# A change to a kernel

A Trainium2 kernel in raw Bass. Each change is traced through the code before it is run; then its result is given, and at the end why.

## The inputs

From the reference program:

~~~python
D_MODEL = 1024
BATCH = 1
SEQ = 512
DEPTH = 1
N_META = 16
HEAD_DIM = 64
N_HEADS = 8
N_KV_HEADS = 2
Q_PER_KV = N_HEADS // N_KV_HEADS
ATTN_W = N_HEADS * HEAD_DIM
KV_W = N_KV_HEADS * HEAD_DIM
F_GROUPS = 8
F_GROUP_DIM = 64
F_W = F_GROUPS * F_GROUP_DIM
MIX_W = ATTN_W + F_W
IN_W = ATTN_W + 2 * KV_W + F_W
WINDOW = 128
BLOCK = 128
D_FF = 2816
ALIBI_MAX = 8.0
EPS = 1e-6
NEG = -1e30
kernel_name = "hybrid_swa_fnet_macaron_encoder"
_drawn_inputs = setup_inputs
def setup_inputs(seed: int = 0) -> dict:
    key = jax.random.key(seed)
    ks = jax.random.split(key, 24)
    f32 = jnp.float32
    def nrm(k, shape, scale):
        return jax.random.normal(k, shape, f32) * scale
    def gain(k, n):
        return 1.0 + 0.05 * jax.random.normal(k, (n,), f32)
    return {
        "x": jax.random.normal(ks[0], (BATCH, SEQ, D_MODEL), f32),
        "meta_tokens": nrm(ks[1], (N_META, D_MODEL), 1.0),
        "ffn1_norm": gain(ks[2], D_MODEL),
        "ffn1_w_gate": nrm(ks[3], (D_MODEL, D_FF), D_MODEL ** -0.5),
        "ffn1_w_up": nrm(ks[4], (D_MODEL, D_FF), D_MODEL ** -0.5),
        "ffn1_w_down": nrm(ks[5], (D_FF, D_MODEL), D_FF ** -0.5),
        "mix_norm": gain(ks[6], D_MODEL),
        "w_in": nrm(ks[7], (D_MODEL, IN_W), D_MODEL ** -0.5),
        "q_norm": gain(ks[8], HEAD_DIM),
        "k_norm": gain(ks[9], HEAD_DIM),
        "sink": nrm(ks[10], (N_HEADS,), 0.5),
        "attn_out_norm": gain(ks[11], ATTN_W),
        "fourier_out_norm": gain(ks[12], F_W),
        "w_out": nrm(ks[13], (MIX_W, D_MODEL), MIX_W ** -0.5),
        "ffn2_norm": gain(ks[14], D_MODEL),
        "ffn2_w_gate": nrm(ks[15], (D_MODEL, D_FF), D_MODEL ** -0.5),
        "ffn2_w_up": nrm(ks[16], (D_MODEL, D_FF), D_MODEL ** -0.5),
        "ffn2_w_down": nrm(ks[17], (D_FF, D_MODEL), D_FF ** -0.5),
        "final_norm": gain(ks[18], D_MODEL),
    }
def setup_inputs(seed=0):
    import zlib
    import numpy as np
    out = dict(_drawn_inputs(seed))
    spreads = {}
    factors = {'q_norm': 2.879, 'ffn2_norm': 3.946, 'sink': 5.015}
    for name, (base, spread) in spreads.items():
        noise = np.random.default_rng([zlib.crc32(name.encode()), seed]).standard_normal(out[name].shape)
        drawn = base * np.exp(spread * noise) if base else spread * noise
        out[name] = __import__('jax').numpy.asarray(drawn.astype(out[name].dtype))
    for name, factor in factors.items():
        out[name] = (out[name] * factor).astype(out[name].dtype)
    return out
~~~

## The kernel

This version passes the check below. Parts that the changes do not touch are left out, as marked.

~~~python
from contextlib import ExitStack
import numpy as np
import concourse.bass as bass
from concourse import mybir
F32 = mybir.dt.float32
F32R = mybir.dt.float32r
ALU = mybir.AluOpType
ACT = mybir.ActivationFunctionType
AX_X = mybir.AxisListType.X
P = 128
D_MODEL, SEQ, N_META = 1024, 512, 16
L = SEQ + N_META
HEAD_DIM, N_HEADS, N_KV = 64, 8, 2
GROUP = N_HEADS // N_KV
# ... lines 15 to 18 left out
IN_W = ATTN_W + 2 * KV_W + F_W
# ... lines 20 to 23 left out
KD = D_MODEL // P
KF = D_FF // P
NB = SEQ // P
HALF = L // 2
X_PARTS = 4
X_COLS = D_MODEL // X_PARTS
RING = 4
SLOT = 8
# ... lines 32 to 34 left out
U_IN = U_FFN1_B + 4 * KD
U_OUT = U_IN + IN_W // P
U_FFN2_A = U_OUT + KD
U_FFN2_B = U_FFN2_A + 2 * KF
IN_ORDER = ["k", "v", "q0", "q1", "f0", "q2", "q3", "f1", "f2", "f3"]
V_AT = IN_ORDER.index("v")
NORMS = ["k"] + [f"q{j}" for j in range(GROUP)]
# ... lines 42 to 60 left out
def constant_tables():
# ... lines 62 to 64 left out
    square = np.concatenate([ident, ones, pair], axis=1)
# ... lines 66 to 112 left out
        self.n, self.first, self.spans, self.tokens = n, first, spans, sum(w for _, w in spans)
        self.unit_a, self.unit_b = unit_a, unit_b
        self.gate_bank, self.up_bank, self.down_bank = gate_bank, up_bank, down_bank
        self.s = sems
def build(nc, t, out):
    with ExitStack() as ctx:
# ... lines 119 to 136 left out
        square = persist("square", [P, 3, P])
# ... lines 138 to 154 left out
        raw = [persist(f"raw{s}", [P, SLOT, P]) for s in range(RING)]
        w_hi = [persist(f"w_hi{s}", [P, SLOT, P], F32R) for s in range(RING)]
        w_lo = [persist(f"w_lo{s}", [P, SLOT, P], F32R) for s in range(RING)]
# ... lines 158 to 205 left out
        ident, ones, pair_ones = square[:, 0, :], square[:, 1, :], square[:, 2, :]
        def sem(name):
# ... lines 208 to 214 stand in the diff
        constants_ready = sem("constants_ready")
        x_turned, x_copied = sem("x_turned"), sem("x_copied")
# ... lines 217 to 227 left out
        waves_done, sine_copied, waves_read = sem("waves_done"), sem("sine_copied"), sem("waves_read")
# ... lines 229 to 237 left out
        attn_sq_ready, attn_sq_summed, gained_ready = sem("attn_sq_ready"), sem("attn_sq_summed"), sem("gained_ready")
# ... lines 239 to 245 left out
        def count(i, k0, k1=0):
            return k0 if i is None else i * k1 + k0
        def need(eng, semaphore, value):
            if not isinstance(value, int) or value > 0:
                eng.wait_ge(semaphore, value)
        FFN = [Ffn(0, 0, [(0, HALF), (HALF, HALF)], U_FFN1_A, U_FFN1_B, [0, 4], [2, 6], [0, 2], ffns[0]),
# ... lines 252 to 257 left out
        HALVES = FFN[0].spans
# ... lines 259 to 266 left out
        def _(sp):
            def raw_slot(n, i=None, per=0):
                need(sp, split_ready, count(i, n + 1 - RING, per))
                return raw[n % RING], raw_landed[n % RING]
# ... lines 271 to 283 stand in the diff
                        src = w_down.rearrange("(k p) n -> p k n", p=P)[:, f0:f0 + n, bass.ds(count(i, k0 * P, k1 * P), P)]
# ... lines 285 to 300 stand in the diff
                if name[0] == "q":
                    for g in range(N_KV):
                        c = (g * GROUP + int(name[1])) * HEAD_DIM
                        sp.dma_start(slot[:, :, g * HEAD_DIM:(g + 1) * HEAD_DIM], w_in[:, :, c:c + HEAD_DIM]).then_inc(landed, 16)
                else:
                    c = ATTN_W + 2 * KV_W + P * int(name[1]) if name[0] == "f" else {"k": ATTN_W, "v": ATTN_W + KV_W}[name]
                    sp.dma_start(slot[:], w_in[:, :, c:c + P]).then_inc(landed, 16)
            for d in range(KD):
                slot, landed = raw_slot(U_OUT + d)
                cols = slice(d * P, (d + 1) * P)
                sp.dma_start(slot[:, 0:4, :], t["w_out"][ATTN_W:, cols].rearrange("(k p) n -> p k n", p=P)).then_inc(landed, 16)
                for g in range(N_KV):
# ... lines 313 to 324 stand in the diff
        def landed_count(n):
            return 16 * sum(transfers(m) for m in range(n % RING, n + 1, RING))
        @block.gpsimd
        def _(pool):
            with nc.allow_non_contiguous_dma(reason="gains by feature: a few KB"):
                for n, name in enumerate(("mix_norm", "ffn2_norm")):
                    pool.dma_start(gains[:, n + 1, :], t[name].rearrange("(k p) -> p k", p=P)).then_inc(small_landed, 16)
                pool.dma_start(out_gain[:, 1, :], t["fourier_out_norm"].rearrange("(k p) -> p k", p=P)).then_inc(small_landed, 16)
                for g in range(N_KV):
                    rows = slice(g * HEAD_DIM, (g + 1) * HEAD_DIM)
                    width_g = GROUP * HEAD_DIM
                    pool.dma_start(out_gain[rows, 0, :], t["attn_out_norm"][g * width_g:(g + 1) * width_g].rearrange(
                        "(j p) -> p j", p=HEAD_DIM)).then_inc(small_landed, 16)
                    pool.dma_start(qk_gain[rows, 0:1], t["q_norm"].rearrange("(p a) -> p a", a=1)).then_inc(small_landed, 16)
                    pool.dma_start(qk_gain[rows, 1:2], t["k_norm"].rearrange("(p a) -> p a", a=1)).then_inc(small_landed, 16)
                pool.dma_start(sinks[:], t["sink"].rearrange("(a h) -> a h", a=1).to_broadcast([P, N_HEADS])).then_inc(small_landed, 16)
# ... lines 341 to 349 left out
            def fourier_lo(c):
                pool.wait_ge(mix_f_hi_ready, c + 1)
                nc.gpsimd.tensor_tensor(mix_f_lo[:, c, :], f_out[:, c, :], mix_f_hi[:, c, :].bitcast(F32),
                                        ALU.subtract).then_inc(mix_f_ready, 1)
            def mix_low(b):
                pool.wait_ge(mix_a_hi_ready, b + 1)
                cols = slice(b * P, (b + 1) * P)
                nc.gpsimd.tensor_tensor(mix_a_lo[:, :, cols], attn_gained[:], mix_a_hi[:, :, cols].bitcast(F32),
                                        ALU.subtract).then_inc(mix_a_ready, 1)
            def split_lo(n):
                pool.wait_ge(hi_ready, n + 1)
                slot = n % RING
                nc.gpsimd.tensor_tensor(w_lo[slot][:], raw[slot][:], w_hi[slot][:].bitcast(F32), ALU.subtract).then_inc(split_ready, 1)
            pool.wait_ge(fsq_ready, 4)
            for c in range(4):
# ... lines 365 to 379 stand in the diff
                total, squares = rstd[:, 0:SEQ], scratch_a[k % 2][:, 0:SEQ]
                if k == 0:
                    nc.gpsimd.tensor_copy(total, squares).then_inc(s.sq_added, 1)
                else:
                    pool.wait_ge(s.sq_added, k)
                    nc.gpsimd.tensor_tensor(total, total, squares, ALU.add).then_inc(s.sq_added, 1)
# ... lines 386 to 389 left out
        def _(act):
            def split_hi(n, tiles, i=None, per=0):
                act.wait_ge(raw_landed[n % RING], count(i, landed_count(n), 16 * per // RING))
                need(act, unit_used, count(i, n + 1 - RING, per))
                nc.scalar.activation(w_hi[n % RING][:, 0:tiles, :], raw[n % RING][:, 0:tiles, :], ACT.Copy).then_inc(hi_ready, 1)
            def gained_hi(norm, ready, k, k1, i, first, spans):
# ... lines 396 to 398 left out
                if norm and k:
                    act.wait_ge(s.sq_added, count(i, k, k1))
                act.wait_ge(ready, count(i, k + 1, k1))
# ... lines 402 to 405 left out
                nc.scalar.activation(scratch_a[k % 2][:, 0:n], xT[:, chunk, first:first + n], ACT.Square).then_inc(s.sq, 1)
# ... lines 407 to 411 left out
            def ffn(f, at_first, at_second):
                s = f.s
                def finish_a(parity, k0, k1, i):
                    act.wait_ge(s.gate_scaled, count(i, k0 + 1, k1))
                    a = scratch_a[parity][:, 0:f.tokens]
                    nc.scalar.activation(a, a, ACT.Silu).then_inc(s.silu_ready, 1)
                    act.wait_ge(s.act_ready, count(i, k0 + 1, k1))
                    nc.scalar.activation(h_hi[:, count(i, k0, k1), 0:f.tokens], scratch_b[parity][:, 0:f.tokens],
                                         ACT.Copy).then_inc(s.h_hi_ready, 1)
                def step_a(parity, k0, k1, i):
                    if k0 == 0:
                        at_first()
                        return
                    if k0 >= 2 or k0 == 1 and f.n == 1:
                        split_hi(f.unit_a + 2 * k0, KD, i, 2 * k1)
                        split_hi(f.unit_a + 2 * k0 + 1, KD, i, 2 * k1)
                    if k0 == 1:
                        at_second()
                    finish_a(1 - parity, k0 - 1, k1, i)
                def finish_b(k0, k1, i):
                    if f.n == 0:
                        gained_hi(1, s.x_updated, k0, k1, i, 0, HALVES)
                    else:
                        act.wait_ge(s.turned, count(i, k0 + 1, k1))
                        for b in range(NB):
                            last = nc.scalar.activation(scratch_a[k0 % 2][:, b * P:(b + 1) * P], ps[:, 6 + k0 % 2, b * P:(b + 1) * P],
                                                        ACT.Square, accum_out=row_sums[:, b, bass.ds(count(i, k0, k1), 1)])
                        last.then_inc(sums_ready, 1)
                def step_b(parity, k0, k1, i):
                    for j, (_, n) in enumerate(DOWN_UNITS):
                        if j == 3:
                            if k0 == 0:
                                finish_a(1, KF - 1, 0, None)
                                nc.scalar.activation(table_load[:], eps[:], ACT.Sqrt)
                            else:
                                finish_b(k0 - 1, k1, i)
                        split_hi(f.unit_b + 4 * k0 + j, n, i, 4 * k1)
                pairs(act, KF, step_a)
                if f.n == 0:
                    act.wait_ge(small_landed, 16 * SMALL)
                pairs(act, KD, step_b)
# ... lines 453 to 456 left out
            nc.scalar.activation(table_load[:], eps[:], ACT.Silu)
            def start():
# ... lines 459 to 466 stand in the diff
                                     accum_out=token_rstd[0:N_META, NB:NB + 1]).then_inc(rows_squared, 1)
                for part in range(X_PARTS):
                    act.wait_ge(x_landed[part], 16)
                for k in range(2, KD):
# ... lines 471 to 476 left out
                    elif b == NB:
# ... lines 478 to 480 left out
                split_hi(FFN[0].unit_a + 2, KD)
                split_hi(FFN[0].unit_a + 3, KD)
            def copy_first_rstd():
                act.wait_ge(rstd_spread, 1)
                nc.scalar.activation(rstd[:, N_META:L], ps[:, 7, :], ACT.Copy)
                nc.scalar.activation(rstd[:, 0:N_META], ps[:, 6, 0:N_META], ACT.Copy).then_inc(norms[0].rstd, 1)
            ffn(FFN[0], start, copy_first_rstd)
            def in_finish(e):
                name = IN_ORDER[e]
                a, b = scratch_a[e % 2], scratch_b[e % 2]
                if name[0] == "f":
                    act.wait_ge(in_read, e + 1)
                    nc.scalar.activation(f_hi[:, int(name[1]), :], b[:], ACT.Copy).then_inc(f_hi_ready, 1)
                elif name != "v":
                    act.wait_ge(in_read, e + 1)
                    nc.scalar.activation(a[:], b[:], ACT.Square).then_inc(qk_sq_ready, 1)
            def v_high():
                act.wait_ge(v_turned, 1)
                act.wait_ge(fills_ready, FILLS)
                for g in range(N_KV):
                    dims = slice(g * HEAD_DIM, (g + 1) * HEAD_DIM)
                    nc.scalar.activation(v_hi[:, g, 1:, dims], ps[:, 6, :].rearrange("p (a n) -> p a n", a=NB)[:, :, dims],
                                         ACT.Copy).then_inc(v_hi_ready, 1)
                    nc.scalar.activation(v_hi[0:N_META, g, 0, dims], ps[0:N_META, 7, dims], ACT.Copy).then_inc(v_hi_ready, 1)
# ... lines 505 to 509 left out
            def qk_hi(n):
                act.wait_ge(qk_normed, n + 1)
                if n == 0:
                    for g in range(N_KV):
                        for at in range(2):
                            nc.scalar.activation(k_hi[at * HEAD_DIM:(at + 1) * HEAD_DIM, g, :],
                                                 k_rows[g * HEAD_DIM:(g + 1) * HEAD_DIM, :], ACT.Copy).then_inc(qk_hi_ready, 1)
                else:
                    b = scratch_b[norm_chunk(n) % 2]
                    for g in range(N_KV):
                        rows = slice(g * HEAD_DIM, (g + 1) * HEAD_DIM)
                        nc.scalar.activation(q_stack[rows, g * GROUP + n - 1, :], b[rows, N_META:L], ACT.Copy).then_inc(qk_hi_ready, 1)
            split_hi(U_IN, KD)
            for j in range(len(IN_ORDER)):
                if j + 1 < len(IN_ORDER) and j:
                    split_hi(U_IN + j + 1, KD)
                if j == 0:
                    gained_hi(1, ffns[0].x_updated, KD - 1, 0, None, 0, HALVES)
# ... lines 528 to 541 stand in the diff
                    act.wait_ge(waves_done, c - 1)
                bank = 3 * (c % 2)
                nc.scalar.activation(z_hi[c % 2][:, 1:, :].rearrange("p a n -> p (a n)"), ps[:, bank:bank + 2, :].rearrange("p a n -> p (a n)"),
                                     ACT.Copy).then_inc(z_hi_ready, 1)
                nc.scalar.activation(z_hi[c % 2][0:N_META, 0, :], ps[0:N_META, bank + 2, 0:2 * P], ACT.Copy).then_inc(z_hi_ready, 1)
            def copy_sine(c):
                act.wait_ge(waves_done, c + 1)
                if c >= 2:
                    act.wait_ge(waves_read, c - 1)
                nc.scalar.activation(scratch_b[c % 2][:, 0:HALF], ps[:, 7, 0:HALF], ACT.Copy).then_inc(sine_copied, 1)
            def square_f(c):
                act.wait_ge(waves_read, c + 1)
# ... lines 554 to 559 stand in the diff
            copy_sine(1)
            square_f(0)
            z_split(3)
            copy_sine(2)
            square_f(1)
            def exps(s, half):
                b, g = STEPS[s]
                n = 2 * s + half
                act.wait_ge(shift_ready, n + 1)
                for h in range(2):
                    head = g * GROUP + 2 * half + h
                    nc.scalar.activation(sink_exp[:, n, h:h + 1], neg_max[:, n, h:h + 1], ACT.Exp, bias=sinks[:, head:head + 1]).then_inc(exp_done, 1)
                need(act, pt_done, SEG_BASE[s - 1] if s >= 2 else 0)
                for h in range(2):
                    nc.scalar.activation(probs[s % 2][:, 2 * half + h, 0:SCORE_W[b]], ps[:, 2 * half + h, 0:SCORE_W[b]], ACT.Exp,
                                         bias=neg_max[:, n, h:h + 1], scale=HEAD_DIM ** -0.5,
                                         accum_out=prob_sums[:, n, h:h + 1]).then_inc(exp_done, 1)
            def scale_last(s):
# ... lines 578 to 580 left out
                nc.scalar.activation(p, p, ACT.Copy, scale=inv_den[:, n, 1:2]).then_inc(last_head_scaled, 1)
            def probs_hi(s, j):
# ... lines 583 to 585 left out
                need(act, pv_used, m - 1)
                nc.scalar.activation(pt_hi[m % 2][0:keys].rearrange("p a n -> p (a n)"), ps[0:keys, 4 + m % 2, :], ACT.Copy).then_inc(pt_hi_ready, 1)
            def square_attn(b):
                act.wait_ge(pv_used, SEG_BASE[2 * b + 2])
                need(act, attn_sq_summed, b)
                nc.scalar.activation(attn_sq[:].rearrange("p a n -> p (a n)"), ps[:, 6, :], ACT.Square).then_inc(attn_sq_ready, 1)
            def mix_hi(b):
                act.wait_ge(gained_ready, b + 1)
                nc.scalar.activation(mix_a_hi[:, :, b * P:(b + 1) * P], attn_gained[:], ACT.Copy).then_inc(mix_a_hi_ready, 1)
            def fourier_hi(c):
                act.wait_ge(f_gained, c + 1)
                nc.scalar.activation(mix_f_hi[:, c, :], f_out[:, c, :], ACT.Copy).then_inc(mix_f_hi_ready, 1)
            exps(0, 0)
# ... lines 599 to 606 stand in the diff
                if g == 0 and b > 0:
                    square_attn(b - 1)
                probs_hi(s, 0)
                probs_hi(s, 1)
                if s + 1 < len(STEPS):
                    exps(s + 1, 0)
# ... lines 613 to 622 stand in the diff
                    exps(s + 1, 1)
                    scale_last(s + 1)
            square_attn(NB - 1)
            mix_hi(NB - 1)
            for d in range(KD):
                if d:
                    split_hi(U_OUT + OUT_AHEAD + d - 1, KD)
# ... lines 630 to 634 left out
                else:
                    gained_hi(2, x_mixed, d - 1, 0, None, N_META, FFN[1].spans)
            def second_norm():
                gained_hi(2, x_mixed, KD - 1, 0, None, N_META, FFN[1].spans)
# ... lines 639 to 647 left out
            for b in range(1, NB, 2):
                nc.scalar.activation(y_rows[:, b, :], y_rows[:, b, :], ACT.Copy, scale=row_rstd[:, b:b + 1]).then_inc(odd_rows_scaled, 1)
        @block.vector
        def _(dve):
            def split_lo(n, tiles, i=None, per=0):
                dve.wait_ge(hi_ready, count(i, n + 1, per))
                s = n % RING
                nc.vector.tensor_tensor(w_lo[s][:, 0:tiles, :], raw[s][:, 0:tiles, :], w_hi[s][:, 0:tiles, :].bitcast(F32),
                                        ALU.subtract).then_inc(split_ready, 1)
            def gained_lo(norm, k, k1, i, first, n):
                chunk = count(i, k, k1)
                dve.wait_ge(norms[norm].hi, count(i, k + 1, k1))
                nc.vector.scalar_tensor_tensor(xg_lo[:, chunk, 0:n], xT[:, chunk, first:first + n], gains[:, norm, bass.ds(chunk, 1)],
                                               xg_hi[:, chunk, 0:n].bitcast(F32), ALU.mult, ALU.subtract).then_inc(norms[norm].ready, 1)
            def add_squares(norm, k, k1, i, n):
                s = norms[norm]
                dve.wait_ge(s.sq, count(i, k + 1, k1))
# ... lines 665 to 667 left out
                dve.wait_ge(s.sq_added, count(i, k, k1))
# ... lines 669 to 680 left out
            def start():
# ... lines 682 to 686 left out
                    nc.vector.tensor_copy(xT[:, k, N_META:L], ps[:, 4 + k % 4, :]).then_inc(x_copied, 1)
                copy(0)
# ... lines 689 to 696 stand in the diff
                    gained_lo(0, k, 0, None, 0, L)
                    if k + 2 < KD:
                        copy(k + 2)
                first_diag()
            def ffn(f, at_first, at_second):
                s = f.s
                r = like(rstd[:, 0:f.tokens], f.spans)
                def scale_gate(parity, k0, k1, i):
                    dve.wait_ge(unit_used, count(i, f.unit_a + 2 * k0 + 1, 2 * k1))
                    nc.vector.tensor_tensor(like(scratch_a[parity][:, 0:f.tokens], f.spans), banks(f.gate_bank[parity], f.spans), r,
                                            ALU.mult).then_inc(s.gate_scaled, 1)
                def finish_a(parity, k0, k1, i):
                    a, b = scratch_a[parity][:, 0:f.tokens], scratch_b[parity][:, 0:f.tokens]
                    dve.wait_ge(unit_used, count(i, f.unit_a + 2 * k0 + 2, 2 * k1))
                    nc.vector.tensor_tensor(like(b, f.spans), banks(f.up_bank[parity], f.spans), r, ALU.mult).then_inc(s.up_scaled, 1)
                    dve.wait_ge(s.up_scaled, count(i, k0 + 1, k1))
                    dve.wait_ge(s.silu_ready, count(i, k0 + 1, k1))
                    nc.vector.tensor_tensor(b, b, a, ALU.mult).then_inc(s.act_ready, 1)
                    dve.wait_ge(s.h_hi_ready, count(i, k0 + 1, k1))
                    chunk = count(i, k0, k1)
                    nc.vector.tensor_tensor(h_lo[:, chunk, 0:f.tokens], b, h_hi[:, chunk, 0:f.tokens].bitcast(F32),
                                            ALU.subtract).then_inc(s.h_ready, 1)
# ... lines 719 to 730 left out
                def finish_b(parity, k0, k1, i):
                    chunk = count(i, k0, k1)
                    x = xT[:, chunk, f.first:L]
                    dve.wait_ge(unit_used, count(i, f.unit_b + 4 * k0 + 4, 4 * k1))
# ... lines 735 to 769 left out
            def in_finish(e):
                b = scratch_b[e % 2]
                dve.wait_ge(unit_used, U_IN + e + 1)
                if e >= 2:
                    name = IN_ORDER[e - 2]
                    if name[0] == "q":
                        done, value = qk_ready, 4 + 2 * NORMS.index(name)
                    else:
                        done, value = {"k": (qk_normed, 1), "v": (v_turned, 1), "f": (f_ready, int(name[-1]) + 1 if name[0] == "f" else 0)}[name[0]]
                    dve.wait_ge(done, value)
                nc.vector.tensor_tensor(like(b[:], HALVES), banks(IN_BANKS[e % 3], HALVES), like(rstd[:], HALVES), ALU.mult).then_inc(in_read, 1)
            def f_low(e):
                c = int(IN_ORDER[e][1])
                dve.wait_ge(f_hi_ready, c + 1)
                nc.vector.tensor_tensor(f_lo[:, c, :], scratch_b[e % 2][:], f_hi[:, c, :].bitcast(F32), ALU.subtract).then_inc(f_ready, 1)
            def v_low():
                dve.wait_ge(v_hi_ready, 2 * N_KV)
                for g in range(N_KV):
                    dims = slice(g * HEAD_DIM, (g + 1) * HEAD_DIM)
                    nc.vector.tensor_tensor(v_lo[:, g, 1:, dims], ps[:, 6, :].rearrange("p (a n) -> p a n", a=NB)[:, :, dims],
                                            v_hi[:, g, 1:, dims].bitcast(F32), ALU.subtract).then_inc(v_ready, 1)
                    nc.vector.tensor_tensor(v_lo[0:N_META, g, 0, dims], ps[0:N_META, 7, dims],
                                            v_hi[0:N_META, g, 0, dims].bitcast(F32), ALU.subtract).then_inc(v_ready, 1)
# ... lines 793 to 804 left out
            def qk_low(n):
                if n == 0:
                    for g in range(N_KV):
                        rows = slice(g * HEAD_DIM, (g + 1) * HEAD_DIM)
                        dve.wait_ge(qk_hi_ready, 2 * g + 2)
                        for at in range(2):
                            nc.vector.tensor_tensor(k_lo[at * HEAD_DIM:(at + 1) * HEAD_DIM, g, :], k_rows[rows, :],
                                                    k_hi[rows, g, :].bitcast(F32), ALU.subtract).then_inc(qk_ready, 1)
                else:
                    b = scratch_b[norm_chunk(n) % 2]
                    for g in range(N_KV):
                        rows, other = slice(g * HEAD_DIM, (g + 1) * HEAD_DIM), slice((1 - g) * HEAD_DIM, (2 - g) * HEAD_DIM)
                        dve.wait_ge(qk_hi_ready, 4 + 2 * (n - 1) + g + 1)
                        nc.vector.tensor_tensor(q_stack[other, g * GROUP + n - 1, :], b[rows, N_META:L],
                                                q_stack[rows, g * GROUP + n - 1, :].bitcast(F32), ALU.subtract).then_inc(qk_ready, 1)
            split_lo(U_IN, KD)
            for j in range(len(IN_ORDER)):
                if j == 0:
                    finish_b(1, KD - 1, 0, None)
# ... lines 824 to 842 stand in the diff
                nc.vector.tensor_tensor(z_lo[c % 2][:, 1:, :].rearrange("p a n -> p (a n)"), ps[:, bank:bank + 2, :].rearrange("p a n -> p (a n)"),
                                        z_hi[c % 2][:, 1:, :].rearrange("p a n -> p (a n)").bitcast(F32), ALU.subtract).then_inc(z_ready, 1)
                nc.vector.tensor_tensor(z_lo[c % 2][0:N_META, 0, :], ps[0:N_META, bank + 2, 0:2 * P],
                                        z_hi[c % 2][0:N_META, 0, :].bitcast(F32), ALU.subtract).then_inc(z_ready, 1)
            def waves(c):
# ... lines 848 to 850 left out
                nc.vector.tensor_tensor(f_out[:, c, 0:near], cosine[:, N_META - 1:HALF - 1], sine[:, N_META - 1:HALF - 1], ALU.subtract)
                nc.vector.tensor_tensor(f_out[:, c, near:SEQ][:, ::-1], cosine, sine, ALU.add).then_inc(waves_read, 1)
            def add_f_squares(c):
                dve.wait_ge(fsq_ready, c + 1)
                if c == 0:
                    nc.vector.tensor_copy(rstd_f[:], scratch_a[0][:, 0:SEQ]).then_inc(fsq_added, 1)
                    return
                dve.wait_ge(fsq_added, c)
                nc.vector.tensor_tensor(rstd_f[:], rstd_f[:], scratch_a[c % 2][:, 0:SEQ], ALU.add).then_inc(fsq_added, 1)
            def set_slopes():
                dve.wait_ge(z_done, 4)
                for h in range(N_HEADS):
# ... lines 863 to 875 stand in the diff
            def maxima(s, half):
                b, g = STEPS[s]
                n = 2 * s + half
                heads = slice(g * GROUP + 2 * half, g * GROUP + 2 * half + 2)
                dve.wait_ge(scores_done, n + 1)
                nc.vector.tensor_reduce(score_max[:, n, :], ps[:, 2 * half:2 * half + 2, 0:SCORE_W[b]], AX_X, ALU.max).then_inc(max_ready, 1)
# ... lines 882 to 884 left out
            def probs_low(s, j):
# ... lines 886 to 888 left out
                nc.vector.tensor_tensor(pt_lo[m % 2][0:keys].rearrange("p a n -> p (a n)"), ps[0:keys, 4 + m % 2, :],
                                        pt_hi[m % 2][0:keys].rearrange("p a n -> p (a n)").bitcast(F32), ALU.subtract).then_inc(pt_ready, 1)
# ... lines 891 to 900 left out
            def gain_attn(b):
# ... lines 902 to 904 left out
                nc.vector.tensor_tensor(attn_gained[:], ps[:, 6, :].rearrange("p (a n) -> p a n", a=GROUP), gain, ALU.mult).then_inc(gained_ready, 1)
            def mix_low(b):
                dve.wait_ge(mix_a_hi_ready, b + 1)
                nc.vector.tensor_tensor(mix_a_lo[:, :, b * P:(b + 1) * P], attn_gained[:], mix_a_hi[:, :, b * P:(b + 1) * P].bitcast(F32),
                                        ALU.subtract).then_inc(mix_a_ready, 1)
# ... lines 910 to 920 left out
            scale_head(0, 1)
            invert_sum(0, 1)
# ... lines 923 to 930 stand in the diff
                    gain_attn(b - 1)
                probs_low(s, 0)
# ... lines 933 to 944 left out
                    probs_low(s, 3)
                if s + 1 < len(STEPS):
# ... lines 947 to 952 stand in the diff
            mix_low(NB - 1)
            dve.wait_ge(f_mean_ready, 1)
            nc.vector.reciprocal(rstd_f[:], rstd_f[:]).then_inc(f_inv_ready, 1)
            attn_inverse(NB - 1)
            def out_finish(e):
                p, x = e % 2, xT[:, e, N_META:L]
                dve.wait_ge(unit_used, U_OUT + e + 1)
# ... lines 960 to 971 left out
            for d in range(KD):
                if d == 0:
                    dve.wait_ge(f_root_ready, 1)
                    dve.wait_ge(split_ready, U_OUT + OUT_AHEAD)
# ... lines 976 to 991 left out
        def _(pe):
# ... lines 993 to 997 left out
            def out_spans(bank, spans):
                return [ps[:, bank + a, 0:n] for a, (_, n) in enumerate(spans)]
# ... lines 1000 to 1006 left out
            def ffn(f, norm, with_first, after_first, free):
                s = f.s
                def step_a(parity, k0, k1, i):
                    unit = f.unit_a + 2 * k0
                    gate, up = out_spans(f.gate_bank[parity], f.spans), out_spans(f.up_bank[parity], f.spans)
                    if k0 < 2:
# ... lines 1013 to 1027 stand in the diff
                        b.then_inc(unit_used, 1)
                        after_first()
                        return
                    for k in range(KD):
                        a = mm3(gate, w_hi[g][:, k], w_lo[g][:, k], *xg(k, f.spans), k == 0, k == KD - 1)
                    a.then_inc(unit_used, 1)
                    pe.wait_ge(split_ready, count(i, unit + 2, 2 * k1))
                    for k in range(KD):
                        b = mm3(up, w_hi[u][:, k], w_lo[u][:, k], *xg(k, f.spans), k == 0, k == KD - 1)
                    b.then_inc(unit_used, 1)
                def turn_rows(k, i=None, k1=0):
                    pe.wait_ge(s.x_updated, count(i, k + 1, k1))
                    need(pe, s.turned_read, count(i, k, k1))
# ... lines 1041 to 1044 left out
                def step_b(parity, k0, k1, i):
# ... lines 1046 to 1048 left out
                    need(pe, s.x_updated, count(i, k0 - 1, k1))
                    for j, (f0, n) in enumerate(DOWN_UNITS):
                        unit = f.unit_b + 4 * k0 + j
                        slot = unit % RING
                        pe.wait_ge(split_ready, count(i, unit + 1, 4 * k1))
                        if k0 == 0:
                            pe.wait_ge(s.h_ready, f0 + n)
                        for m in range(n):
                            h = f0 + m
                            a = mm3(y, w_hi[slot][:, m], w_lo[slot][:, m], [h_hi[:, h, c:c + w] for c, w in f.spans],
                                    [h_lo[:, h, c:c + w] for c, w in f.spans], h == 0, h == KF - 1)
                        a.then_inc(unit_used, 1)
                        if j == 1 and k0 >= 1 and f.n == 1:
                            turn_rows(k0 - 1, i, k1)
# ... lines 1063 to 1069 stand in the diff
            last.then_inc(x_turned, 1)
            def turn_x(k):
                need(pe, x_copied, k - 3)
                if k % (X_COLS // P) == 0:
                    pe.wait_ge(x_landed[k * P // X_COLS], 16)
                for b in range(NB):
# ... lines 1076 to 1081 stand in the diff
                    last = nc.tensor.matmul(ps[:, 7, b * P:(b + 1) * P], ones, rstd_diag[:, b, :], start=True, stop=True)
                last.then_inc(rstd_spread, 1)
            turn_x(0)
            turn_x(1)
            def turn_more(k):
                for ahead in ([2, 3] if k == 0 else [k + 3]):
                    if ahead < KD:
                        turn_x(ahead)
            ffn(FFN[0], 0, turn_more, spread_rstd,
# ... lines 1091 to 1103 left out
            def turn_values():
                v = scratch_b[V_AT % 2]
                pe.wait_ge(in_read, V_AT + 1)
# ... lines 1107 to 1111 left out
            for j, name in enumerate(IN_ORDER):
                slot = (U_IN + j) % RING
                outs = out_spans(IN_BANKS[j % 3], HALVES)
                pe.wait_ge(split_ready, U_IN + j + 1)
# ... lines 1116 to 1176 left out
            def turn_probs(s, j):
# ... lines 1178 to 1180 left out
                need(pe, pt_ready, m - 1)
# ... lines 1182 to 1189 left out
            def weigh_values(s, j):
                b, g = STEPS[s]
# ... lines 1192 to 1199 stand in the diff
                last.then_inc(pv_used, 1)
            def sum_attn_squares(b):
# ... lines 1202 to 1217 left out
            position_stage(2)
            scores(0, 0)
# ... lines 1220 to 1226 stand in the diff
                turn_probs(s, 0)
                turn_probs(s, 1)
# ... lines 1229 to 1253 left out
            for d in range(2):
                pe.wait_ge(split_ready, U_OUT + d + 1)
# ... lines 1256 to 1258 left out
            for d in range(KD):
                if d >= 2:
                    pe.wait_ge(split_ready, U_OUT + d + 1)
# ... lines 1262 to 1271 left out
OUT_AHEAD = 3
# ... lines 1273 to 1287 left out
~~~

## The check

Each version is built for the chip and then run in the instruction-level simulator with its race detector on. The run must end, and the outputs must be finite and agree with the reference within bounds. A version can fail by a data race, a semaphore race, a deadlock, NaN or inf, wrong values, a read of memory that it has not written, or a refusal by the build. The simulator fills memory that was never written with NaN and refuses most reads of bytes that still belong to an earlier tile.

## Change 1, to the kernel above

~~~diff
--- before.py
+++ after.py
@@ -208,7 +208,8 @@
             return ctx.enter_context(nc.semaphore(name))
         x_landed = [sem(f"x_landed{i}") for i in range(X_PARTS)]
         meta_landed, first_gain_landed = sem("meta_landed"), sem("first_gain_landed")
-        square_landed, small_landed = sem("square_landed"), sem("small_landed")
+        ident_landed, ones_landed, small_landed = sem("ident_landed"), sem("ones_landed"), sem("small_landed")
+        first_hi_ready, first_split_ready = sem("first_hi_ready"), sem("first_split_ready")
         mix_tables_landed, position_landed, gain_row_landed = sem("mix_tables_landed"), sem("position_landed"), sem("gain_row_landed")
         raw_landed = [sem(f"raw_landed{s}") for s in range(RING)]
         hi_ready, split_ready, unit_used = sem("hi_ready"), sem("split_ready"), sem("unit_used")
@@ -271,13 +272,14 @@
             def load_columns(w, unit, column, i=None, per=0):
                 slot, landed = raw_slot(unit, i, per)
                 sp.dma_start(slot[:], w.rearrange("(k p) n -> p k n", p=P)[:, :, bass.ds(column, P)]).then_inc(landed, 16)
-            def ffn(f, after_first, w_gate, w_up, w_down):
+            def ffn(f, first, w_gate, w_up, w_down):
                 def step_a(parity, k0, k1, i):
+                    if k0 == 0 and f.n == 0:
+                        first()
+                        return
                     column = count(i, k0 * P, k1 * P)
                     load_columns(w_gate, f.unit_a + 2 * k0, column, i, 2 * k1)
                     load_columns(w_up, f.unit_a + 2 * k0 + 1, column, i, 2 * k1)
-                    if k0 == 0:
-                        after_first()
                 def step_b(parity, k0, k1, i):
                     for j, (f0, n) in enumerate(DOWN_UNITS):
                         slot, landed = raw_slot(f.unit_b + 4 * k0 + j, i, 4 * k1)
@@ -285,16 +287,25 @@
                         sp.dma_start(slot[:, 0:n, :], src).then_inc(landed, 16)
                 pairs(sp, KF, step_a)
                 pairs(sp, KD, step_b)
-            sp.dma_start(square[:], t["square"].rearrange("p (a n) -> p a n", a=3)).then_inc(square_landed, 16)
+            squares = t["square"].rearrange("p (a n) -> p a n", a=3)
+            sp.dma_start(square[:, 0, :], squares[:, 0, :]).then_inc(ident_landed, 16)
             x_by_block = t["x"][0].rearrange("(b p) n -> p b n", p=P)
             def load_x(part):
                 cols = slice(part * X_COLS, (part + 1) * X_COLS)
                 sp.dma_start(x_rows[:, :, cols], x_by_block[:, :, cols]).then_inc(x_landed[part], 16)
-            def rest_of_x():
-                for part in range(1, X_PARTS):
+            def first_weights(half):
+                tiles = slice(half * SLOT // 2, (half + 1) * SLOT // 2)
+                for u, name in enumerate(("ffn1_w_gate", "ffn1_w_up")):
+                    sp.dma_start(raw[u][:, tiles, :], t[name].rearrange("(k p) n -> p k n", p=P)[:, tiles, 0:P]).then_inc(raw_landed[u], 16)
+            def first_loads():
+                load_x(0)
+                first_weights(0)
+                load_x(1)
+                first_weights(1)
+                for part in range(2, X_PARTS):
                     load_x(part)
-            load_x(0)
-            ffn(FFN[0], rest_of_x, t["ffn1_w_gate"], t["ffn1_w_up"], t["ffn1_w_down"])
+                sp.dma_start(square[:, 1:, :], squares[:, 1:, :]).then_inc(ones_landed, 16)
+            ffn(FFN[0], first_loads, t["ffn1_w_gate"], t["ffn1_w_up"], t["ffn1_w_down"])
             w_in = t["w_in"].rearrange("(k p) n -> p k n", p=P)
             for j, name in enumerate(IN_ORDER):
                 slot, landed = raw_slot(U_IN + j)
@@ -313,12 +324,14 @@
                     rows = slice(g * GROUP * HEAD_DIM, (g + 1) * GROUP * HEAD_DIM)
                     sp.dma_start(slot[g * HEAD_DIM:(g + 1) * HEAD_DIM, 4:8, :],
                                  t["w_out"][rows, cols].rearrange("(j p) n -> p j n", p=HEAD_DIM)).then_inc(landed, 16)
-            ffn(FFN[1], lambda: None, t["ffn2_w_gate"], t["ffn2_w_up"], t["ffn2_w_down"])
+            ffn(FFN[1], None, t["ffn2_w_gate"], t["ffn2_w_up"], t["ffn2_w_down"])
             for b in range(NB):
                 sp.wait_ge(odd_rows_scaled if b % 2 else even_rows_scaled, b // 2 + 1)
                 sp.dma_start(out[0, b * P:(b + 1) * P, :], y_rows[:, b, :]).then_inc(stored, 16)
             sp.wait_ge(stored, 16 * NB)
         def transfers(n):
+            if n < 2:
+                return 2
             if U_IN <= n < U_OUT:
                 return 2 if IN_ORDER[n - U_IN][0] == "q" else 1
             return 3 if U_OUT <= n < U_FFN2_A else 1
@@ -365,15 +378,15 @@
                 nc.gpsimd.tensor_scalar(f_out[:, c, :], f_out[:, c, :], out_gain[:, 1, c:c + 1], None, ALU.mult).then_inc(f_gained, 1)
             pool.wait_ge(f_gained, 4)
             fourier_lo(0)
+            mix_low(0)
             fourier_lo(1)
-            mix_low(0)
             fourier_lo(2)
+            mix_low(1)
             fourier_lo(3)
-            mix_low(1)
-            for ahead in range(OUT_AHEAD - 1):
-                split_lo(U_OUT + ahead)
+            split_lo(U_OUT)
             mix_low(2)
-            split_lo(U_OUT + OUT_AHEAD - 1)
+            split_lo(U_OUT + 1)
+            split_lo(U_OUT + 2)
             for k in range(KD):
                 s = norms[2]
                 pool.wait_ge(s.sq, k + 1)
@@ -459,8 +472,11 @@
                 act.wait_ge(first_gain_landed, 16)
                 gained_hi(0, x_copied, 0, 0, None, 0, HALVES)
                 gained_hi(0, x_copied, 1, 0, None, 0, HALVES)
-                split_hi(FFN[0].unit_a, KD)
-                split_hi(FFN[0].unit_a + 1, KD)
+                for half in range(2):
+                    tiles = slice(half * SLOT // 2, (half + 1) * SLOT // 2)
+                    for u in range(2):
+                        act.wait_ge(raw_landed[u], 16 * (half + 1))
+                        nc.scalar.activation(w_hi[u][:, tiles, :], raw[u][:, tiles, :], ACT.Copy).then_inc((first_hi_ready, hi_ready)[half], 1)
                 act.wait_ge(meta_landed, 16)
                 act.wait_ge(constants_ready, 2)
                 nc.scalar.activation(squared_rows[0:N_META, :], meta_rows[0:N_META, :], ACT.Square,
@@ -528,14 +544,13 @@
                     split_hi(U_IN + 1, KD)
                     norm_root(1, 6, HALVES)
                 else:
+                    if j - 2 == V_AT:
+                        v_high()
                     in_finish(j - 1)
-                if j - 2 == V_AT:
-                    v_high()
-                elif j >= 2 and IN_ORDER[j - 2] in NORMS:
+                if j >= 2 and IN_ORDER[j - 2] in NORMS:
                     n = NORMS.index(IN_ORDER[j - 2])
                     qk_root(n)
                     qk_hi(n)
-            in_finish(len(IN_ORDER) - 1)
             def z_split(c):
                 act.wait_ge(z_done, c + 1)
                 if c >= 2:
@@ -554,6 +569,7 @@
                 need(act, fsq_added, c - 1)
                 nc.scalar.activation(scratch_a[c % 2][:, 0:SEQ], f_out[:, c, :], ACT.Square).then_inc(fsq_ready, 1)
             z_split(0)
+            in_finish(len(IN_ORDER) - 1)
             z_split(1)
             copy_sine(0)
             z_split(2)
@@ -599,8 +615,6 @@
             exps(0, 1)
             scale_last(0)
             copy_sine(3)
-            square_f(2)
-            square_f(3)
             for s in range(len(STEPS)):
                 b, g = STEPS[s]
                 n_seg = len(segments(b))
@@ -613,10 +627,13 @@
                 probs_hi(s, 2)
                 if g == 0 and b > 0:
                     mix_hi(b - 1)
-                if s < 4:
-                    fourier_hi(s)
-                elif s < 4 + OUT_AHEAD:
-                    split_hi(U_OUT + s - 4, KD)
+                if s == 0:
+                    square_f(2)
+                    square_f(3)
+                elif s <= 4:
+                    fourier_hi(s - 1)
+                else:
+                    split_hi(U_OUT + s - 5, KD)
                 if n_seg == 4:
                     probs_hi(s, 3)
                 if s + 1 < len(STEPS):
@@ -689,8 +706,12 @@
                 copy(1)
                 gained_lo(0, 0, 0, None, 0, L)
                 gained_lo(0, 1, 0, None, 0, L)
-                split_lo(FFN[0].unit_a, KD)
-                split_lo(FFN[0].unit_a + 1, KD)
+                for half in range(2):
+                    tiles = slice(half * SLOT // 2, (half + 1) * SLOT // 2)
+                    for u in range(2):
+                        dve.wait_ge((first_hi_ready, hi_ready)[half], u + 1)
+                        nc.vector.tensor_tensor(w_lo[u][:, tiles, :], raw[u][:, tiles, :], w_hi[u][:, tiles, :].bitcast(F32),
+                                                ALU.subtract).then_inc((first_split_ready, split_ready)[half], 1)
                 copy(2)
                 copy(3)
                 for k in range(2, KD):
@@ -824,19 +845,18 @@
                     split_lo(U_IN + 1, KD)
                     norm_inverse(1, L)
                 else:
+                    if j - 2 == V_AT:
+                        v_low()
                     in_finish(j - 1)
                     if j + 1 < len(IN_ORDER):
                         split_lo(U_IN + j + 1, KD)
                     if IN_ORDER[j - 1][0] == "f":
                         f_low(j - 1)
-                if j - 2 == V_AT:
-                    v_low()
-                elif j >= 2 and IN_ORDER[j - 2] in NORMS:
+                if j >= 2 and IN_ORDER[j - 2] in NORMS:
                     n = NORMS.index(IN_ORDER[j - 2])
                     qk_norm(n)
                     qk_low(n)
             in_finish(len(IN_ORDER) - 1)
-            f_low(len(IN_ORDER) - 1)
             def z_low(c):
                 bank = 3 * (c % 2)
                 dve.wait_ge(z_hi_ready, 2 * (c + 1))
@@ -863,13 +883,14 @@
                     last = nc.vector.tensor_scalar(slopes[:, h, :], ident, 2.0 ** -(h + 1) * HEAD_DIM ** 0.5, None, ALU.mult)
                 last.then_inc(slopes_ready, 1)
             z_low(0)
+            f_low(len(IN_ORDER) - 1)
             z_low(1)
             nc.vector.tensor_scalar(neg_sinks[:], sinks[:], -1.0, None, ALU.mult).then_inc(neg_sinks_ready, 1)
             waves(0)
             z_low(2)
             waves(1)
+            set_slopes()
             z_low(3)
-            set_slopes()
             waves(2)
             add_f_squares(0)
             add_f_squares(1)
@@ -923,8 +944,6 @@
             scale_head(0, 2)
             waves(3)
             maxima(1, 0)
-            add_f_squares(2)
-            add_f_squares(3)
             for s in range(len(STEPS)):
                 b, g = STEPS[s]
                 if g == 0 and b > 0:
@@ -947,6 +966,9 @@
                     scale_head(s + 1, 1)
                     invert_sum(s + 1, 1)
                     scale_head(s + 1, 2)
+                if s == 0:
+                    add_f_squares(2)
+                    add_f_squares(3)
                 if s + 2 < len(STEPS):
                     maxima(s + 2, 0)
             gain_attn(NB - 1)
@@ -1013,15 +1035,21 @@
                         free(k0)
                     else:
                         pe.wait_ge(s.up_scaled, count(i, k0 - 1, k1))
-                    pe.wait_ge(split_ready, count(i, unit + 1, 2 * k1))
+                    early = k0 == 0 and f.n == 0
+                    if early:
+                        pe.wait_ge(first_split_ready, 2)
+                    else:
+                        pe.wait_ge(split_ready, count(i, unit + 1, 2 * k1))
                     g, u = unit % RING, (unit + 1) % RING
                     if k0 == 0:
                         for k in range(KD):
                             pe.wait_ge(norms[norm].ready, k + 1)
+                            if early and k == SLOT // 2:
+                                pe.wait_ge(split_ready, unit + 2)
                             a = mm3(gate, w_hi[g][:, k], w_lo[g][:, k], *xg(k, f.spans), k == 0, k == KD - 1)
                             if k == KD - 1:
                                 a.then_inc(unit_used, 1)
-                            if k == 0:
+                            if k == 0 and not early:
                                 pe.wait_ge(split_ready, unit + 2)
                             b = mm3(up, w_hi[u][:, k], w_lo[u][:, k], *xg(k, f.spans), k == 0, k == KD - 1)
                             with_first(k)
@@ -1063,7 +1091,7 @@
                 pairs(pe, KF, step_a)
                 pairs(pe, KD, step_b)
                 return turn_rows
-            pe.wait_ge(square_landed, 16)
+            pe.wait_ge(ident_landed, 16)
             pe.wait_ge(meta_landed, 16)
             for k in range(KD):
                 last = nc.tensor.transpose(ps[:, 3, k * N_META:(k + 1) * N_META], meta_rows[0:N_META, k * P:(k + 1) * P], ident[0:N_META, 0:N_META])
@@ -1076,6 +1104,7 @@
                     last = nc.tensor.transpose(ps[:, 4 + k % 4, b * P:(b + 1) * P], x_rows[:, b, k * P:(k + 1) * P], ident)
                 last.then_inc(x_turned, 1)
             def spread_rstd():
+                pe.wait_ge(ones_landed, 16)
                 pe.wait_ge(diag_ready, 1)
                 nc.tensor.matmul(ps[:, 6, 0:N_META], ones[0:N_META, :], rstd_diag[0:N_META, NB, 0:N_META], start=True, stop=True)
                 for b in range(NB):
@@ -1192,8 +1221,10 @@
                 m = SEG_BASE[s] + j
                 _, keys, n = segments(b)[j]
                 pe.wait_ge(pt_ready, m + 1)
-                if j == 0 and g == 0:
-                    need(pe, gained_ready, b)
+                if m == 0:
+                    pe.wait_ge(waves_read, 4)
+                elif j == 0 and g == 0:
+                    pe.wait_ge(gained_ready, b)
                 ph, pl = (x[m % 2][0:keys].rearrange("p a n -> p (a n)") for x in (pt_hi, pt_lo))
                 last = mm3([ps[:, 6, :]], v_hi[0:keys, g, n, :], v_lo[0:keys, g, n, :], [ph], [pl],
                            g == 0 and j == 0, g == N_KV - 1 and j == len(segments(b)) - 1)
@@ -1220,7 +1251,6 @@
             scores(0, 1)
             position_stage(3)
             scores(1, 0)
-            pe.wait_ge(waves_read, 4)
             for s in range(len(STEPS)):
                 b, g = STEPS[s]
                 last = len(segments(b)) - 1
~~~

### Trace

1. Hunks in order.
 - Semaphores: `square_landed` becomes `ident_landed` and `ones_landed`; `first_hi_ready` and `first_split_ready` are new.
 - SP `ffn`: step 0 of the first FFN calls `first` and returns.
 - SP start: `square` loads as plane 0 and planes 1-2; `raw[0]` and `raw[1]` load in halves on `raw_landed[0]` and `raw_landed[1]`; x parts are interleaved.
 - FFN[1] passes `None`; `transfers(n)` gives 2 for n < 2.
 - Pool: `fourier_lo`, `mix_low` and `split_lo` are reordered.
 - ACT start: units 0 and 1 split in halves.
 - ACT in-loop: `v_high` moves before `in_finish(j - 1)`; `in_finish(9)` moves after `z_split(0)`.
 - ACT attention: `square_f(2)`, `square_f(3)`, `fourier_hi` and `split_hi` move by a step.
 - DVE: halves at the start; `v_low`, `f_low(9)`, `set_slopes` and `add_f_squares` move.
 - PE: `first_split_ready` wait, `ident_landed`, `ones_landed`, and the `waves_read` wait moves into `weigh_values`.

2. Split of `square`. PE waits `ident_landed` 16 before its first transpose. DVE readers of `ident`, such as `set_slopes`, come after PE work that followed that wait. `ones` is first read on a printed line in `spread_rstd`, which now waits `ones_landed` 16. The pair plane rides in the same DMA as `ones`, and PE passes that wait before the later stages. Each of the two semaphores has one DMA, so 16 means that DMA. This closes.

3. SP step 0. For f.n == 0 and k0 == 0, `first()` loads units 0 and 1 without `raw_slot`; the old call needed split_ready of 0 + 1 - 4 = -3, which `need` skips anyway. For FFN[1], k0 == 0 falls through to `load_columns`, and `None` is never called. This closes.

4. Counts on `raw_landed`. Units 0 and 1 each have two DMAs, 32 in total. For n = 4, `landed_count(4)` is 16 * (2 + 1) = 48; for n = 5 it is also 48; for n = 2 it is 16. The loop increment `16 * per // RING` is untouched because the units loaded in the loops still have one transfer. The totals agree.

5. The half waits. Is 16 on `raw_landed[0]` tied to half 0? SP issues, with no wait anywhere between: `load_x(0)`, then `first_weights(0)` for u = 0 and u = 1, then `load_x(1)`, then `first_weights(1)` for u = 0 and u = 1. Each ends in `.then_inc(raw_landed[u], 16)`. So `raw_landed[0]` has two DMAs in flight at once, writing raw[0][:, 0:4, :] and raw[0][:, 4:8, :].
 ACT then runs, for half = 0 and u = 0, `act.wait_ge(raw_landed[u], 16 * (half + 1))`, which is 16, and reads `raw[0][:, 0:4, :]`. The 16 is the sum of up to 16 separate +1 writes per DMA. Half 1 can contribute some of them before a slow engine has delivered half 0.

6. Could the common SP queue order the two? The Trainium skill's DMA page says that completion is not FIFO per issuing engine. It also says that two DMAs in flight on one semaphore can let an intermediate wait pass before the earlier one has landed, since early engine completions of the later fill the count. Both halves have 128 partitions outermost, so each runs on 16 engines. A mix such as 15 increments from half 0 and 1 from half 1 meets 16 with one engine's partitions of half 0 still stale.

7. Does another line order half 1 after ACT's first wait? SP's stream has no wait on `first_hi_ready` or any other semaphore before the second pair. ACT's earlier waits for `x_copied`, through `gained_hi`, depend on x part 0 and on PE and DVE, and `first_gain_landed` is raised by another load. Part 0 is on its own `x_landed[0]`, and nothing makes `raw_landed[0]` reach 16 from half 0 alone. The wait of 32 for half 1 is sound, since it is the total. The wait of 16 is not. The same holds for `raw_landed[1]`. Other multi-transfer units, such as the q units with two DMAs, wait for their full count, so this intermediate wait is new.

8. Halves downstream. DVE waits `first_hi_ready` 1 and 2, then `hi_ready` 1 and 2; ACT raises them in the order u = 0, u = 1 per half. PE waits `first_split_ready` 2, uses tiles 0 to 3, and at k = 4 waits `split_ready` 2. `up` reads tile 4 after that. Slot 0 is refilled for unit 4 once `split_ready` is 1, raised by DVE's second subtract of slot 0, which follows its first on the same FIFO engine. No cycle: neither ACT's nor DVE's half steps need PE's first matmul. This part closes.

9. V reorder. At j = 3 `v_high` waits `v_turned` 1, and DVE's `v_low` waits `v_hi_ready` 4 before `in_finish(2)`. `turn_values` waits for `in_read` 2, produced by DVE at j = 2. Unit 3's split is also done at j = 2. The place of the `turn_values` call is left out, so a cycle is not established.

10. Fourier tail. DVE's `in_finish(9)` precedes `z_low(0)`, so ACT's wait for `in_read` 10 after `z_split(0)` is met. `f_low(9)` waits `f_hi_ready` 4, which that ACT step provides. `copy_sine(1)` overwrites scratch_b[1] only after `waves_done` 2, and `f_low(9)` precedes `z_low(1)` on DVE. The PE side of z is left out.

11. Attention loop. At s = 0 ACT's `square_f(2)` and `square_f(3)` need `waves_read` 4 (DVE's `waves(3)`, before its loop) and `fsq_added` 2 (`add_f_squares(1)`, earlier). DVE's `add_f_squares(2)` waits `fsq_ready` 3, already issued by ACT before `exps(1, 1)`. `fourier_hi(0)` to `fourier_hi(3)` run at s = 1 to 4, `split_hi` at s = 5 to 7, covering U_OUT to U_OUT + 2. Pool's `mix_low(0)` meets `mix_hi(0)` at s = 2, before `fourier_hi(1)` at the same step; `split_lo(U_OUT)` meets s = 5, then `mix_low(2)` s = 6. No cycle. `weigh_values` writes bank 6 first at m = 0, behind `waves_read` 4; `turn_probs` uses banks 4 and 5. The cosine bank is left out.

12. Weighing. The only established fault is in step 5: a wait for 16 on a semaphore that two unordered DMAs raise. It exists on every schedule of issue, because SP puts no wait between the halves, and it also leaves ACT's read of half 0 unordered. The detector should meet it at the start, as a wait that different increments can satisfy. The forecast is a semaphore race on `raw_landed[0]`.

Verdict before the run: it fails with a semaphore race (chance of passing: 9 in 100).

### Result

The version failed with a semaphore race.

~~~text
SemaphoreRace: Activation (I-551) waits for semaphore $114 raw_landed0 >= 16, which can be met by SP (I-132) (incremented it to 16) and also by SP (I-135) (incremented it to 32): on hardware the wait may pass after either.
~~~

## Trying a fix

Step 5 already found this: SP's I-132 and I-135 are the two half loads of `raw[0]`, and Activation's I-551 is the wait for 16 on `raw_landed0`. Each first half needs its own semaphore; `raw_landed[1]` is mended alike, and `transfers` drops back to one counted load.

~~~diff
--- before.py
+++ after.py
@@ -211,4 +211,5 @@
         ident_landed, ones_landed, small_landed = sem("ident_landed"), sem("ones_landed"), sem("small_landed")
         first_hi_ready, first_split_ready = sem("first_hi_ready"), sem("first_split_ready")
+        first_raw_landed = [sem(f"first_raw_landed{u}") for u in range(2)]
         mix_tables_landed, position_landed, gain_row_landed = sem("mix_tables_landed"), sem("position_landed"), sem("gain_row_landed")
         raw_landed = [sem(f"raw_landed{s}") for s in range(RING)]
@@ -297,5 +298,5 @@
                 tiles = slice(half * SLOT // 2, (half + 1) * SLOT // 2)
                 for u, name in enumerate(("ffn1_w_gate", "ffn1_w_up")):
-                    sp.dma_start(raw[u][:, tiles, :], t[name].rearrange("(k p) n -> p k n", p=P)[:, tiles, 0:P]).then_inc(raw_landed[u], 16)
+                    sp.dma_start(raw[u][:, tiles, :], t[name].rearrange("(k p) n -> p k n", p=P)[:, tiles, 0:P]).then_inc((first_raw_landed, raw_landed)[half][u], 16)
             def first_loads():
                 load_x(0)
@@ -331,6 +332,4 @@
             sp.wait_ge(stored, 16 * NB)
         def transfers(n):
-            if n < 2:
-                return 2
             if U_IN <= n < U_OUT:
                 return 2 if IN_ORDER[n - U_IN][0] == "q" else 1
@@ -476,5 +475,5 @@
                     tiles = slice(half * SLOT // 2, (half + 1) * SLOT // 2)
                     for u in range(2):
-                        act.wait_ge(raw_landed[u], 16 * (half + 1))
+                        act.wait_ge((first_raw_landed, raw_landed)[half][u], 16)
                         nc.scalar.activation(w_hi[u][:, tiles, :], raw[u][:, tiles, :], ACT.Copy).then_inc((first_hi_ready, hi_ready)[half], 1)
                 act.wait_ge(meta_landed, 16)
~~~

Each wait for 16 now has one load behind it. The next load on `raw_landed[0]`, unit 4, is issued after `split_ready` 1, hence after ACT's wait, and `landed_count(4)` is 32, matching two loads. Two more semaphores are needed. The main risk is a second fault hidden behind this one: the moved V steps and the Fourier tail rest partly on left-out PE lines. That risk seems moderate, so a pass is likely. Chance of passing: 80 in 100.

The patched version passed the check.

The run confirms the cause: with one semaphore per first half, the check passes, and the patch cures the fault; the patched version was not run on a chip. It gives up two semaphores and no overlap: the loads keep their order and each half can still be split as it lands.

## Why change 1 failed

The rule behind the message, for DMA increments on one semaphore: one that a wait does not count must be ordered after that wait or after the increments that it counts. The increment of I-135 is ordered after neither. The Trainium skill's DMA page gives the mechanism: two DMAs in flight on one semaphore can fill each other's count. Before the change `raw[0]` and `raw[1]` were each filled by one load, and ACT waited for its full count. A chip could be harmed too: by that page ACT could copy tiles of half 0 that have not landed.

The trace in hindsight. The forecast was right. Step 5 decided it, step 6 gave the completion rule and step 7 found no wait on SP between the halves. The counts 48, 48 and 16 in step 4 hold for the failing version; in the patched version units 4 and 5 wait for 32. Steps 9 to 11 left doubts on unprinted lines (the `turn_values` call, the PE side of z, the cosine bank). The patched version keeps those reorderings and passes the check, which settles them for the simulator only. The trace named no second fault, and the run showed none.

To carry over. When one load is cut into several DMAs so that a consumer can start on the first piece, check each partial wait on a shared semaphore: the increments that it does not count must be ordered after the wait or after the increments that it counts. Where they are not, give the piece its own semaphore or wait for the full total.
